# A change to a kernel

A Trainium2 kernel in Tile. Each change is traced through the code before it is run; then its result is given, and at the end why.

## The reference

~~~python
import numpy as np
def setup_inputs():
    N, E, D = 512, 65536, 1024
    return {
        "features": np.random.randn(N, D).astype(np.float32),
        "src": np.random.randint(0, N, size=(E,)).astype(np.int64),
        "dst": np.random.randint(0, N, size=(E,)).astype(np.int64),
        "w": np.random.randn(D, D).astype(np.float32),
    }
def reference(features, src, dst, w):
    N, D = features.shape
    src_feat = features[src]
    msg = src_feat @ w
    out = np.zeros((N, D), dtype=np.float32)
    np.add.at(out, dst, msg)
    return out.astype(np.float32)
import numpy as _np_drawn
_drawn = setup_inputs
def setup_inputs():
    _np_drawn.random.seed(125018694)
    return _drawn()
~~~

## The kernel

This version passes the check below.

~~~python
from contextlib import ExitStack
import concourse.bass as bass
import concourse.tile as tile
from concourse import bass_utils, mybir
from concourse._compat import with_exitstack
from concourse.masks import make_identity
F32 = mybir.dt.float32
F16 = mybir.dt.float16
BF16 = mybir.dt.bfloat16
F8 = mybir.dt.float8e5
I32 = mybir.dt.int32
I16 = mybir.dt.int16
Alu = mybir.AluOpType
Act = mybir.ActivationFunctionType
DR = mybir.MatmulPerfMode.DoubleRow
P = 128
N = 512
D = 1024
E = 65536
NT = E // P
NS = N // P
ND = D // P
LANES = 4
KR = 32
BK = 4
BT = LANES * BK
NB = NT // BT
NG = NT // LANES
WD, WS = 64, 32
NW = WS + WD
FAR = -(2.0 ** 32)
UNIT = 2.0 ** 14
CHUNKS = (32, 64, 96, 160, 160)
def count_in_full(ctx, tc, sb, ring, psum, raw, f_sb, w_sb, ident, out):
    nc = tc.nc
    ft_sb = sb.tile([P, ND, NS, P], F16, name="ft_sb")
    h_sb = sb.tile([P, NS, D], F16, name="h_sb")
    for i in range(NS):
        ps = psum.tile([P, ND, P], F16, name="ft_ps", tag="bank")
        for m in range(ND):
            nc.tensor.transpose(ps[:, m, :], f_sb[:, i, m * P : (m + 1) * P], ident[:])
        nc.vector.tensor_copy(ft_sb[:, :, i, :], ps[:])
        for h in range(2):
            ps = psum.tile([P, 512], F32, name="h_ps", tag="bank")
            for m in range(ND):
                nc.tensor.matmul(
                    ps[:], ft_sb[:, m, i, :], w_sb[:, m, h * 512 : (h + 1) * 512], start=(m == 0), stop=(m == ND - 1)
                )
            nc.vector.tensor_copy(h_sb[:, i, h * 512 : (h + 1) * 512], ps[:])
    W = 4
    wide = sb.tile([P, N], I16, name="wide")
    nc.gpsimd.iota(wide[:], pattern=[[1, N]], base=0, channel_multiplier=0)
    zero = sb.tile([P, N], BF16, name="zero")
    nc.vector.memset(zero[:], 0.0)
    full = [psum.tile([P, N], F32, name=f"full{i}", tag="bank") for i in range(NS)]
    for i in range(NS):
        nc.tensor.matmul(full[i][:], zero[:, 0:P], zero[:], start=True, stop=False, skip_group_check=True)
    key = sb.tile([P, 2, W], I16, name="key")
    hot = sb.tile([P, 2, W, N], BF16, name="hot")
    with tc.For_i(0, NT, W) as t:
        nc.vector.tensor_copy(key[:, 0, :], raw[:, 1, bass.ds(t, W), 0])
        nc.vector.tensor_copy(key[:, 1, :], raw[:, 0, bass.ds(t, W), 0])
        for a in range(2):
            nc.vector.tensor_tensor(
                hot[:, a],
                wide[:].unsqueeze(1).broadcast_to([P, W, N]),
                key[:, a].unsqueeze(2).broadcast_to([P, W, N]),
                op=Alu.is_equal,
            )
        for u in range(W):
            for i in range(NS):
                nc.tensor.matmul(
                    full[i][:], hot[:, 0, u, 256 * (i // 2) + i % 2 : 256 * (i // 2) + 256 : 2], hot[:, 1, u, :],
                    start=False, stop=False, skip_group_check=True,
                )
    whole = sb.tile([P, N], I32, name="whole")
    part = sb.tile([P, N], I32, name="part")
    c16 = sb.tile([P, 2, NS, N], F16, name="c16")
    for i in range(NS):
        nc.tensor.matmul(full[i][:], zero[:, 0:P], zero[:], start=False, stop=True, skip_group_check=True)
        nc.vector.tensor_copy(whole[:], full[i][:])
        nc.vector.tensor_scalar(part[:], whole[:], 255, None, op0=Alu.bitwise_and)
        nc.vector.tensor_copy(c16[:, 0, i, :], part[:])
        nc.vector.tensor_scalar(part[:], whole[:], 8, None, op0=Alu.logical_shift_right)
        nc.vector.tensor_copy(c16[:, 1, i, :], part[:])
    for b in range(NS):
        o_sb = ring.tile([P, D], F32, name="o_full", tag="o_sb")
        for h in range(2):
            ps = [psum.tile([P, 512], F32, name=f"part_ps{a}", tag="bank") for a in range(2)]
            for a in range(2):
                for i in range(NS):
                    nc.tensor.matmul(
                        ps[a][:], c16[:, a, i, b * P : (b + 1) * P], h_sb[:, i, h * 512 : (h + 1) * 512],
                        start=(i == 0), stop=(i == NS - 1),
                    )
            o = o_sb[:, h * 512 : (h + 1) * 512]
            nc.vector.tensor_copy(o, ps[0][:])
            nc.vector.scalar_tensor_tensor(o, ps[1][:], 256.0, o, op0=Alu.mult, op1=Alu.add)
        nc.sync.dma_start(out[b * P : (b + 1) * P, :], o_sb[:])
@with_exitstack
def kernel_body(
    ctx: ExitStack,
    tc: tile.TileContext,
    features: bass.AP,
    src: bass.AP,
    dst: bass.AP,
    w: bass.AP,
    out: bass.AP,
):
    nc = tc.nc
    sb = ctx.enter_context(tc.tile_pool(name="sb", bufs=1))
    ring = ctx.enter_context(tc.tile_pool(name="ring", bufs=4))
    acc = ctx.enter_context(tc.tile_pool(name="acc", bufs=1, space=bass.MemoryType.PSUM))
    psum = ctx.enter_context(tc.tile_pool(name="psum", bufs=7, space=bass.MemoryType.PSUM))
    def bank(name, dtype=F32, cols=512):
        return psum.tile([P, cols], dtype, name=name, tag="bank")
    order = ExitStack()
    order.enter_context(tc.manual_schedule())
    v = nc.vector
    raw = sb.tile([P, 2, NT, 4], I16, name="raw")
    src_v = src.rearrange("(p j) -> p j", p=P)
    dst_v = dst.rearrange("(p j) -> p j", p=P)
    for lo, hi in ((0, 32), (32, 128), (128, NT)):
        nc.sync.dma_start(raw[:, 0, lo:hi], dst_v[:, lo:hi].bitcast(I16))
        nc.sync.dma_start(raw[:, 1, lo:hi], src_v[:, lo:hi].bitcast(I16))
    f_sb = sb.tile([P, NS, D], F16, name="f_sb")
    w_sb = sb.tile([P, ND, D], F16, name="w_sb")
    def load_f(a):
        nc.gpsimd.dma_start(
            f_sb[:, 2 * a : 2 * a + 2, :],
            features[256 * a : 256 * a + 256, :].rearrange("(p b) d -> p b d", b=2),
        )
    def load_w(h):
        nc.gpsimd.dma_start(
            w_sb[:, 4 * h : 4 * h + 4, :],
            w[512 * h : 512 * h + 512, :].rearrange("(m p) d -> p m d", p=P),
        )
    lane_row = sb.tile([P, 1], I16, name="lane_row")
    nc.gpsimd.iota(lane_row[:], pattern=[[0, 1]], base=0, channel_multiplier=1)
    ident = sb.tile([P, P], F16, name="ident")
    make_identity(nc, ident[:])
    ones = sb.tile([P, 1], F32, name="ones")
    nc.gpsimd.memset(ones[:], 1.0)
    blank = sb.tile([P, 512], BF16, name="blank")
    v.memset(blank[:], 0.0)
    junk = bank("junk")
    def warm(n):
        for _ in range(n):
            nc.tensor.matmul(junk[:], blank[:, 0:P], blank[:], start=True, stop=True)
    wkey = sb.tile([P, 3, 3], I16, name="wkey")
    codes = sb.tile([P, 3, KR], BF16, name="codes")
    code_t = sb.tile([P, 3, KR], BF16, name="code_t")
    v.memset(codes[:], 0.0)
    for j in range(2):
        v.tensor_scalar(
            wkey[:, :, j], lane_row[:].broadcast_to([P, 3]), 2 * j, 3,
            op0=Alu.logical_shift_right, op1=Alu.bitwise_and,
        )
    v.tensor_scalar(wkey[:, 0, 2:3], lane_row[:], 4, 1, op0=Alu.logical_shift_right, op1=Alu.bitwise_and)
    v.tensor_scalar(wkey[:, 1, 2:3], wkey[:, 0, 2:3], 2.0, None, op0=Alu.add)
    v.tensor_copy(wkey[:, 2, 2:3], wkey[:, 0, 2:3])
    def code(o, keys, k):
        v.tensor_scalar(o, keys, float(k), FAR, op0=Alu.not_equal, op1=Alu.mult)
    for k in range(4):
        code(codes[:, 0:2, k : k + 17 : 8], wkey[:, 0:2, :], k)
        code(codes[:, 2, 4 + k : 13 + k : 8], wkey[:, 2, 0:2], k)
        code(codes[:, 2, 20 + k : 21 + k], wkey[:, 2, 2:3], k % 2)
        v.memset(codes[:, 0:2, 24 + k : 25 + k], 60.0 * 256.0 ** k)
    v.memset(codes[:, 2, 28:29], 1.0)
    v.transpose(code_t[:].rearrange("p g w -> p (g w)"), codes[:].rearrange("p g r -> p (g r)"))
    warm(10)
    x16 = sb.tile([P, 2, NT], I16, name="x16")
    odd = sb.tile([P, 2, NT], I16, name="odd")
    top = sb.tile([P, NT], I16, name="top")
    byte = sb.tile([P, NT], BF16, name="byte")
    todo = []
    ready = [0]
    def do(n):
        for _ in range(min(n, len(todo))):
            op, z = todo.pop(0)
            op()
            ready[0] = z or ready[0]
    def then(op, z=None):
        todo.append((op, z))
    def bits(o, x, sh, m):
        then(lambda: v.tensor_scalar(o, x, sh, m, op0=Alu.logical_shift_right, op1=Alu.bitwise_and))
    def mac(o, a, s, b):
        then(lambda: v.scalar_tensor_tensor(o, a, s, b, op0=Alu.mult, op1=Alu.add))
    def lin(o, a, s, b):
        then(lambda: v.tensor_scalar(o, a, float(s), float(b), op0=Alu.mult, op1=Alu.add))
    dig = sb.tile([P, 4, 2, NT], I16, name="dig")
    rows = sb.tile([P, NG, P], BF16, name="rows")
    def prep(lo, n):
        c = slice(lo, lo + n)
        z = (lo + n) // BK
        feat = ring.tile([P, n // BK, KR, BK], BF16, name="feat", tag="feat", bufs=2, padded_shape=[P, max(CHUNKS) // BK, KR, BK])
        def by4(x):
            return x.rearrange("p (g t) -> p g t", t=BK)
        def hot4(k):
            then(lambda: v.tensor_scalar(
                feat[:, :, k : KR : 4, :].rearrange("p g j t -> p j g t"),
                dig[:, :, :, c].rearrange("p j a (g t) -> p (j a) g t", t=BK),
                float(k), None, op0=Alu.is_equal))
        then(lambda: v.tensor_copy(x16[:, :, c], raw[:, :, c, 0]))
        for j in range(3):
            bits(dig[:, j, :, c], x16[:, :, c], 3 + 2 * j, 3)
        bits(dig[:, 3, :, c], x16[:, :, c], 1, 3)
        bits(odd[:, :, c], x16[:, :, c], 0, 1)
        bits(top[:, c], x16[:, 1, c], 8, 1)
        hot4(0)
        mac(top[:, c], top[:, c], 2.0, odd[:, 1, c])
        hot4(1)
        mac(top[:, c], odd[:, 0, c], 4.0, top[:, c])
        hot4(2)
        lin(byte[:, c], top[:, c], 12, 4)
        hot4(3)
        mac(feat[:].bitcast(I16)[:, :, 28, :], by4(dig[:, 3, 1, c]), 1024.0, by4(byte[:].bitcast(I16)[:, c]))
        def turn(g0, g1):
            then(lambda: v.transpose(
                rows[:, g0:g1, :].rearrange("p g e -> p (g e)").bitcast(I32),
                feat[:, g0 - lo // BK : g1 - lo // BK].rearrange("p g r t -> p (g r t)").bitcast(I32)
                .rearrange("p (g r t) -> p g t r", r=KR, t=2),
            ), g1)
        for g0 in range(lo // BK, z, 8):
            turn(g0, min(g0 + 8, z))
    hot = [None] * NB
    def score(b):
        ps = [psum.tile([P, BK, NW], F32, name=f"score{l}", tag="bank", padded_shape=[P, BK, 128]) for l in range(LANES)]
        for k in range(BK):
            for l in range(LANES):
                r = slice(KR * l, KR * l + KR)
                nc.tensor.matmul(
                    ps[l][:, k, :], rows[r, b * BK + k, :], code_t[r].rearrange("r g w -> r (g w)"), start=True, stop=True
                )
        return ps
    def clip(b, ps):
        hot[b] = [ring.tile([P, BK, NW], I32, name=f"hot{l}", tag="hot", bufs=16) for l in range(LANES)]
        for l in range(LANES):
            if l % 2 == 0 or (b % 4 == 1 and l == 3) or b < 2:
                nc.scalar.activation(hot[b][l][:], ps[l][:], Act.Relu)
            else:
                v.tensor_scalar(hot[b][l][:], ps[l][:], 0.0, None, op0=Alu.max)
                do(2)
    cnt = acc.tile([P, 256], F32, name="cnt", tag="cnt", padded_shape=[P, 512])
    def count(b):
        for l in range(LANES):
            o8 = hot[b][l][:].rearrange("p k w -> p (k w)").bitcast(F8).rearrange("p (k c) -> p k c", k=BK)
            for k in range(0, BK, 2):
                nc.tensor.matmul(
                    cnt[:],
                    o8[:, k : k + 2, 4 * WD : 4 * NW],
                    o8[:, k : k + 2, 0 : 4 * WD],
                    start=(b == 0 and l == 0 and k == 0),
                    stop=(b == NB - 1 and l == LANES - 1 and k == BK - 2),
                    perf_mode=DR,
                )
    lo = 0
    for n in CHUNKS:
        prep(lo, n)
        lo += n
    def need(z):
        while ready[0] < z:
            do(1)
    AHEAD = 2
    for b in range(NB + AHEAD):
        if b < NB:
            need((b + 1) * BK)
            clip(b, score(b))
        if b >= AHEAD:
            count(b - AHEAD)
        if b == 14:
            go = sb.tile([1, 1], I16, name="go")
            nc.gpsimd.tensor_copy(go[:], x16[0:1, 0, NT - 1 : NT])
            load_f(0)
            load_f(1)
            load_w(0)
            load_w(1)
    v_i = sb.tile([P, 256], I32, name="v_i")
    v.tensor_scalar(v_i[:], cnt[:], UNIT, None, op0=Alu.mult)
    c_sb = sb.tile([P, NS, 2, 256], F16, name="c_sb")
    sums = sb.tile([P, 9], F32, name="sums")
    for i in range(NS):
        for j in range(2):
            k = 3 * i + 12 * j
            dig_i = sb.tile([P, 256], I32, name=f"dig{i}{j}")
            if k == 21:
                v.tensor_scalar(dig_i[:], v_i[:], k, None, op0=Alu.logical_shift_right)
            else:
                v.tensor_scalar(dig_i[:], v_i[:], k, 7, op0=Alu.logical_shift_right, op1=Alu.bitwise_and)
            nc.scalar.activation(
                c_sb[:, i, j, :], dig_i[:], Act.Copy, accum_out=sums[:, 2 * i + j : 2 * i + j + 1]
            )
    v.tensor_reduce(sums[:, 8:9], cnt[:], axis=mybir.AxisListType.X, op=Alu.max)
    v.tensor_scalar(sums[:, 8:9], sums[:, 8:9], 2.0**24 / UNIT, 2.0**20, op0=Alu.is_ge, op1=Alu.mult)
    rs = sb.tile([P, 1], F32, name="rs")
    v.tensor_reduce(rs[:], sums[:], axis=mybir.AxisListType.X, op=Alu.add)
    at_ps = [bank(f"at{m}") for m in range(ND - 1)]
    at_ps.append(acc.tile([P, 512], F32, name="at_last", tag="cnt"))
    for i in range(NS):
        for m in range(ND):
            nc.tensor.matmul(
                at_ps[m][:], f_sb[:, i, m * P : (m + 1) * P], c_sb[:, i].rearrange("p j c -> p (j c)"),
                start=(i == 0), stop=(i == NS - 1),
            )
    at_sb = sb.tile([P, ND, 2, 2, P], F16, name="at_sb")
    for m in range(ND):
        (v.tensor_copy if m % 2 else nc.scalar.copy)(at_sb[:, m].rearrange("p j b c -> p (j b c)"), at_ps[m][:])
    out_v = out.rearrange("(b p two) d -> two b p d", p=P, two=2)
    flag = sb.tile([1, 1], I32, name="flag")
    for n, (j, b) in enumerate(((0, 0), (0, 1), (1, 0), (1, 1))):
        o_sb = ring.tile([P, D], F32, name="o_sb", tag="o_sb")
        for h in range(2):
            c = slice(h * 512, h * 512 + 512)
            ps = bank("o_ps")
            for m in range(ND):
                nc.tensor.matmul(ps[:], at_sb[:, m, j, b, :], w_sb[:, m, c], start=(m == 0), stop=(m == ND - 1))
            (nc.scalar.copy if h == 0 else v.tensor_copy)(o_sb[:, c], ps[:])
            nc.sync.dma_start(out_v[j, b, :, c], o_sb[:, c])
        if n == 0:
            tot_ps = psum.tile([1, 1], F32, name="tot_ps", tag="bank", padded_shape=[P, 512])
            nc.tensor.matmul(tot_ps[:], rs[:], ones[:], start=True, stop=True)
            v.tensor_scalar(flag[:], tot_ps[:], float(E), None, op0=Alu.not_equal)
    order.close()
    over = nc.values_load(flag[0:1, 0:1], min_val=0, max_val=1)
    with tc.If(over > 0):
        count_in_full(ctx, tc, sb, ring, psum, raw, f_sb, w_sb, ident, out)
_INS = ['features', 'src', 'dst', 'w']
_OUTS = [((512, 1024), 'float32')]
def kernel(**inputs):
    import numpy as _np
    import concourse.bacc as _bacc
    import concourse.tile as _tile
    from concourse import mybir as _mybir
    from concourse.bass_utils import run_bass_kernel_spmd as _run
    nc = _bacc.Bacc("TRN2", target_bir_lowering=False, num_devices=1)
    arrays, args = {}, []
    for name in _INS:
        a = _np.ascontiguousarray(inputs[name])
        if a.dtype.kind in "iu":
            a = a.astype(_np.int64)
        arrays[f"in_{name}_dram"] = a
        args.append(nc.dram_tensor(f"in_{name}_dram", a.shape, _mybir.dt.from_np(a.dtype), kind="ExternalInput").ap())
    for i, (shape, dtype) in enumerate(_OUTS):
        dt = _mybir.dt.from_np(_np.dtype(dtype))
        args.append(nc.dram_tensor(f"out_{i}_dram", shape, dt, kind="ExternalOutput").ap())
    with _tile.TileContext(nc) as tc:
        kernel_body(tc, *args)
    r = _run(nc, [arrays], core_ids=[0])
    got = tuple(r.results[0][f"out_{i}_dram"] for i in range(len(_OUTS)))
    return got[0]
~~~

## The check

Each version is built for the chip and then run in the instruction-level simulator with its race detector on. The run must end, and the outputs must be finite and agree with the reference within bounds. A version can fail by a data race, a semaphore race, a deadlock, NaN or inf, wrong values, a read of memory that it has not written, or a refusal by the build. The simulator fills memory that was never written with NaN and refuses most reads of bytes that still belong to an earlier tile. Tile gives a tile its slot at its first write; tiles of one tag take their slots in the order in which the code first writes them, while other ready work may be reordered; a deadlock over slots is found when the kernel is built. The race detector takes semaphore waits and drains, with what follows from them, as order. Queue order serves between TensorE's matmuls and transposes, except in the row-tile case below; on another engine it does not order a compute instruction's write after an earlier compute instruction's read, whatever the distance. It also counts as data races, when nothing orders them, two engines on one PSUM bank and 32-partition quadrant, reads included; two matmuls from different row tiles of one tiling mode into one bank and quadrant; and two Pool instructions in which different Q7 cores both read or both write the same 16 partitions, the cores being counted from each operand's start partition. A wait on an engine's compute instruction covers its earlier compute instructions. Most reads of SBUF or PSUM bytes last written under another tensor's name are refused, padding included.

## Change 1, to the kernel above

~~~diff
--- before.py
+++ after.py
@@ -22,6 +22,7 @@
 ND = D // P
 LANES = 4
 KR = 32
+KU = 29
 BK = 4
 BT = LANES * BK
 NB = NT // BT
@@ -47,6 +48,17 @@
                     ps[:], ft_sb[:, m, i, :], w_sb[:, m, h * 512 : (h + 1) * 512], start=(m == 0), stop=(m == ND - 1)
                 )
             nc.vector.tensor_copy(h_sb[:, i, h * 512 : (h + 1) * 512], ps[:])
+    keys = sb.tile([P, 2, NT], I16, name="keys")
+    low = sb.tile([P, NT], I16, name="low")
+    nc.vector.tensor_copy(keys[:, 1, :], raw[:, 0, :, 0])
+    nc.vector.tensor_copy(low[:], raw[:, 1, :, 0])
+    nc.vector.tensor_scalar(keys[:, 0, :], low[:], 384, None, op0=Alu.bitwise_and)
+    nc.vector.tensor_scalar(low[:], low[:], 127, None, op0=Alu.bitwise_and)
+    half = sb.tile([P, 2, NT], I16, name="half")
+    nc.vector.tensor_scalar(half[:, 0, :], low[:], 1, None, op0=Alu.logical_shift_right)
+    nc.vector.tensor_scalar(half[:, 1, :], low[:], 1, 6, op0=Alu.bitwise_and, op1=Alu.logical_shift_left)
+    for a in range(2):
+        nc.vector.tensor_tensor(keys[:, 0, :], keys[:, 0, :], half[:, a, :], op=Alu.add)
     W = 4
     wide = sb.tile([P, N], I16, name="wide")
     nc.gpsimd.iota(wide[:], pattern=[[1, N]], base=0, channel_multiplier=0)
@@ -58,8 +70,8 @@
     key = sb.tile([P, 2, W], I16, name="key")
     hot = sb.tile([P, 2, W, N], BF16, name="hot")
     with tc.For_i(0, NT, W) as t:
-        nc.vector.tensor_copy(key[:, 0, :], raw[:, 1, bass.ds(t, W), 0])
-        nc.vector.tensor_copy(key[:, 1, :], raw[:, 0, bass.ds(t, W), 0])
+        nc.vector.tensor_copy(key[:, 0, :], keys[:, 0, bass.ds(t, W)])
+        nc.vector.tensor_copy(key[:, 1, :], keys[:, 1, bass.ds(t, W)])
         for a in range(2):
             nc.vector.tensor_tensor(
                 hot[:, a],
@@ -70,7 +82,7 @@
         for u in range(W):
             for i in range(NS):
                 nc.tensor.matmul(
-                    full[i][:], hot[:, 0, u, 256 * (i // 2) + i % 2 : 256 * (i // 2) + 256 : 2], hot[:, 1, u, :],
+                    full[i][:], hot[:, 0, u, i * P : (i + 1) * P], hot[:, 1, u, :],
                     start=False, stop=False, skip_group_check=True,
                 )
     whole = sb.tile([P, N], I32, name="whole")
@@ -127,8 +139,7 @@
     w_sb = sb.tile([P, ND, D], F16, name="w_sb")
     def load_f(a):
         nc.gpsimd.dma_start(
-            f_sb[:, 2 * a : 2 * a + 2, :],
-            features[256 * a : 256 * a + 256, :].rearrange("(p b) d -> p b d", b=2),
+            f_sb[64 * a : 64 * a + 64], features.rearrange("(i q a) d -> a q i d", i=NS, a=2)[a]
         )
     def load_w(h):
         nc.gpsimd.dma_start(
@@ -141,6 +152,9 @@
     make_identity(nc, ident[:])
     ones = sb.tile([P, 1], F32, name="ones")
     nc.gpsimd.memset(ones[:], 1.0)
+    feats = [sb.tile([P, max(CHUNKS) // BK, KR, BK], BF16, name=f"feat{a}") for a in range(2)]
+    for a in range(2):
+        nc.gpsimd.memset(feats[a][:, :, KU:KR, :], 0.0)
     blank = sb.tile([P, 512], BF16, name="blank")
     v.memset(blank[:], 0.0)
     junk = bank("junk")
@@ -170,57 +184,63 @@
     v.transpose(code_t[:].rearrange("p g w -> p (g w)"), codes[:].rearrange("p g r -> p (g r)"))
     warm(10)
     x16 = sb.tile([P, 2, NT], I16, name="x16")
-    odd = sb.tile([P, 2, NT], I16, name="odd")
-    top = sb.tile([P, NT], I16, name="top")
+    odd = sb.tile([P, NT], I16, name="odd")
+    field = sb.tile([P, NT], I16, name="field")
     byte = sb.tile([P, NT], BF16, name="byte")
     todo = []
     ready = [0]
-    def do(n):
-        for _ in range(min(n, len(todo))):
-            op, z = todo.pop(0)
-            op()
-            ready[0] = z or ready[0]
-    def then(op, z=None):
-        todo.append((op, z))
-    def bits(o, x, sh, m):
-        then(lambda: v.tensor_scalar(o, x, sh, m, op0=Alu.logical_shift_right, op1=Alu.bitwise_and))
-    def mac(o, a, s, b):
-        then(lambda: v.scalar_tensor_tensor(o, a, s, b, op0=Alu.mult, op1=Alu.add))
-    def lin(o, a, s, b):
-        then(lambda: v.tensor_scalar(o, a, float(s), float(b), op0=Alu.mult, op1=Alu.add))
+    credit = [0.0]
+    def do():
+        op, ns, z = todo.pop(0)
+        op()
+        credit[0] -= ns
+        ready[0] = z or ready[0]
+    def spend(ns):
+        credit[0] += ns
+        while todo and credit[0] >= todo[0][1]:
+            do()
+    def need(z):
+        while ready[0] < z:
+            do()
+    def then(op, n, rate, z=None):
+        todo.append((op, 70 + n * rate, z))
+    def bits(o, x, sh, m, n):
+        then(lambda: v.tensor_scalar(o, x, sh, m, op0=Alu.logical_shift_right, op1=Alu.bitwise_and), n, 0.26)
+    def mac(o, a, s, b, n):
+        then(lambda: v.scalar_tensor_tensor(o, a, s, b, op0=Alu.mult, op1=Alu.add), n, 1.04)
     dig = sb.tile([P, 4, 2, NT], I16, name="dig")
     rows = sb.tile([P, NG, P], BF16, name="rows")
-    def prep(lo, n):
+    def prep(a, lo, n):
         c = slice(lo, lo + n)
         z = (lo + n) // BK
-        feat = ring.tile([P, n // BK, KR, BK], BF16, name="feat", tag="feat", bufs=2, padded_shape=[P, max(CHUNKS) // BK, KR, BK])
+        feat = feats[a % 2][:, 0 : n // BK]
         def by4(x):
             return x.rearrange("p (g t) -> p g t", t=BK)
         def hot4(k):
             then(lambda: v.tensor_scalar(
-                feat[:, :, k : KR : 4, :].rearrange("p g j t -> p j g t"),
-                dig[:, :, :, c].rearrange("p j a (g t) -> p (j a) g t", t=BK),
-                float(k), None, op0=Alu.is_equal))
-        then(lambda: v.tensor_copy(x16[:, :, c], raw[:, :, c, 0]))
-        for j in range(3):
-            bits(dig[:, j, :, c], x16[:, :, c], 3 + 2 * j, 3)
-        bits(dig[:, 3, :, c], x16[:, :, c], 1, 3)
-        bits(odd[:, :, c], x16[:, :, c], 0, 1)
-        bits(top[:, c], x16[:, 1, c], 8, 1)
-        hot4(0)
-        mac(top[:, c], top[:, c], 2.0, odd[:, 1, c])
-        hot4(1)
-        mac(top[:, c], odd[:, 0, c], 4.0, top[:, c])
-        hot4(2)
-        lin(byte[:, c], top[:, c], 12, 4)
-        hot4(3)
-        mac(feat[:].bitcast(I16)[:, :, 28, :], by4(dig[:, 3, 1, c]), 1024.0, by4(byte[:].bitcast(I16)[:, c]))
+                feat[:, :, k : k + 25 : 4, :].rearrange("p g j t -> p j g t"),
+                dig[:].rearrange("p j a c -> p (j a) c")[:, 0:7, c].rearrange("p j (g t) -> p j g t", t=BK),
+                float(k), None, op0=Alu.is_equal), 7 * n, 0.26)
+        then(lambda: v.tensor_copy(x16[:, :, c], raw[:, :, c, 0]), 2 * n, 1.04)
+        x, xd, xs = x16[:, :, c], x16[:, 0, c], x16[:, 1, c]
+        bits(field[:, c], xs, 7, 3, n)
+        bits(odd[:, c], xd, 0, 1, n)
+        bits(dig[:, 0, :, c], x, 3, 3, 2 * n)
+        mac(field[:, c], odd[:, c], 4.0, field[:, c], n)
+        bits(dig[:, 1, :, c], x, 5, 3, 2 * n)
+        then(lambda: v.tensor_scalar(byte[:, c], field[:, c], 12.0, 4.0, op0=Alu.mult, op1=Alu.add), n, 0.26)
+        bits(dig[:, 2, 0, c], xd, 7, 3, n)
+        bits(dig[:, 2, 1, c], xs, 0, 1, n)
+        bits(dig[:, 3, :, c], x, 1, 3, 2 * n)
+        for k in range(4):
+            hot4(k)
+        mac(feat.bitcast(I16)[:, :, 28, :], by4(dig[:, 3, 1, c]), 1024.0, by4(byte[:].bitcast(I16)[:, c]), n)
         def turn(g0, g1):
             then(lambda: v.transpose(
                 rows[:, g0:g1, :].rearrange("p g e -> p (g e)").bitcast(I32),
                 feat[:, g0 - lo // BK : g1 - lo // BK].rearrange("p g r t -> p (g r t)").bitcast(I32)
                 .rearrange("p (g r t) -> p g t r", r=KR, t=2),
-            ), g1)
+            ), 16 * 4 * (g1 - g0), 1.04, g1)
         for g0 in range(lo // BK, z, 8):
             turn(g0, min(g0 + 8, z))
     hot = [None] * NB
@@ -228,7 +248,7 @@
         ps = [psum.tile([P, BK, NW], F32, name=f"score{l}", tag="bank", padded_shape=[P, BK, 128]) for l in range(LANES)]
         for k in range(BK):
             for l in range(LANES):
-                r = slice(KR * l, KR * l + KR)
+                r = slice(KR * l, KR * l + KU)
                 nc.tensor.matmul(
                     ps[l][:, k, :], rows[r, b * BK + k, :], code_t[r].rearrange("r g w -> r (g w)"), start=True, stop=True
                 )
@@ -236,11 +256,11 @@
     def clip(b, ps):
         hot[b] = [ring.tile([P, BK, NW], I32, name=f"hot{l}", tag="hot", bufs=16) for l in range(LANES)]
         for l in range(LANES):
-            if l % 2 == 0 or (b % 4 == 1 and l == 3) or b < 2:
+            if l in (() if b < 2 else (1, )):
+                v.tensor_scalar(hot[b][l][:], ps[l][:], 0.0, None, op0=Alu.max)
+            else:
                 nc.scalar.activation(hot[b][l][:], ps[l][:], Act.Relu)
-            else:
-                v.tensor_scalar(hot[b][l][:], ps[l][:], 0.0, None, op0=Alu.max)
-                do(2)
+        spend(800)
     cnt = acc.tile([P, 256], F32, name="cnt", tag="cnt", padded_shape=[P, 512])
     def count(b):
         for l in range(LANES):
@@ -254,13 +274,8 @@
                     stop=(b == NB - 1 and l == LANES - 1 and k == BK - 2),
                     perf_mode=DR,
                 )
-    lo = 0
-    for n in CHUNKS:
-        prep(lo, n)
-        lo += n
-    def need(z):
-        while ready[0] < z:
-            do(1)
+    for a, n in enumerate(CHUNKS):
+        prep(a, sum(CHUNKS[:a]), n)
     AHEAD = 2
     for b in range(NB + AHEAD):
         if b < NB:
@@ -270,7 +285,7 @@
             count(b - AHEAD)
         if b == 14:
             go = sb.tile([1, 1], I16, name="go")
-            nc.gpsimd.tensor_copy(go[:], x16[0:1, 0, NT - 1 : NT])
+            nc.gpsimd.tensor_copy(go[:], x16[0:1, 0, ready[0] * BK - 1 : ready[0] * BK])
             load_f(0)
             load_f(1)
             load_w(0)
~~~

### Trace

1. Hunks in order.
- `KU = 29`.
- Fallback: new `keys`, `low`, `half`; loop copies read `keys`; the lhsT slice of `hot` becomes contiguous.
- `load_f`: destination `f_sb[64a:64a+64]`, source `(i q a) d -> a q i d`.
- New `feats[0..1]` in `sb`; GpSimd memset of rows 29..31.
- `odd` reshaped, `field` in place of `top`; `do`/`spend`/`need` on a credit.
- `prep`: `feat` is a view of `feats[a % 2]`; `hot4` writes 7 rows; new digit meanings.
- `score`: contraction over 29 rows.
- `clip`: VectorE takes lane 1 for b ≥ 2; `spend(800)`.
- `prep` loop; the `go` copy reads column `ready[0]*BK - 1`.

2. Who writes `feat`? `k : k + 25 : 4` gives rows k..k+24, seven rows, so k = 0..3 covers 0..27. The `mac` writes row 28, the memset rows 29..31. Formerly `hot4(0)` wrote row 28 and the `mac` overwrote it, so nothing is lost. `turn` reads all 32 rows, all written under the name `feat{a}`. The memset's range is traced before the first `turn`, so Tile draws that dependency. The `(j a)` merge of the whole `dig` has strides 1024 and 512 and is valid; `0:7` is six digit planes plus dst digit 3, every one written by `bits` before `hot4`.

3. Reuse of `feats`. Chunk 2 writes `feats[0]` groups 0..23 after chunk 0's `turn` read groups 0..7. The queue `todo` is first in, first out, so the trace has the read first, and Tile tracks the write-after-read on the same tile and emits the wait. Largest view 160/4 = 40 groups equals the shape. Space matches the old two padded slots of 10240 B each.

4. Score with 29 rows. `rows[r]` and `code_t[r]` start at partitions 0, 32, 64, 96 as before, with matching counts. Rows 29..31 of `codes` are 0, so dropping them leaves the sum unchanged. Each lane keeps its own PSUM tile, so row tiles stay in separate banks. In `clip` each `ps[l]` has one reader. The VectorE `max` was used before with the same operands.

5. Schedule of `todo`. Chunk 0 costs are forced by `need(4)`: ready = 8, credit about −2500. b=0,1 add 1600. `need(12)` at b=2 forces chunk 1 up to its first turn (ready 16), about 2450 more; b=4 forces ready 24. Chunk 2 (groups 24..48), chunk 3 (48..88) and chunk 4 (88..128) follow. `need((b+1)*4)` always precedes `score(b)`, and by b=31, with `need(128)`, the list is drained. At b=14 ready is at least 60, so one of 64, 72, 80, 88 or higher; column ready·4 − 1 ≥ 255 lies in a chunk whose `x16` copy was the first op of that chunk and is already traced. The read is of written bytes and at most 511.

6. Row meaning. Row 4·(2j+a)+k is digit j of side a (0 = dst, 1 = src) equal to k. Rows 0,8,16 are dst digits at shifts 3,5,7; rows 4,12,20 are src; 24..27 are dst bits 1-2. Group 0 matches dst digit 2 against w bit 4 (0,1), group 1 against 2,3: dst bits 7,8, as `bits(dig[:, 2, 0, c], xd, 7, 3)` gives. Column in 256 = 4·(dst>>3) + byte (dst bits 1-2) = dst>>1. Unchanged.

7. Src side. Group 2 compares rows 20..23 with `k % 2` against w bit 4. New digit 2 of src is bit 0, values 0 or 1, so rows 20 or 21 are hot: w = (s bits 3-4) + 4·(s bits 5-6) + 16·(s bit 0). The byte position within the 32-bit word comes from row 28: `dig[:, 3, 1]`·1024 added to the bf16 bits of `byte`. 1024 is 8 exponent steps, a factor 256 per unit of s bits 1-2. Partition p = 4w + (s bits 1-2) = 64·(s&1) + ((s>>1) & 63).

8. Field. New: field = (s bits 7-8) + 4·(dst bit 0). Old: `top` = 2·bit 8 + bit 0 + 4·dst odd. `byte` = 12·field + 4, from 4 to 88; as fp8e5 bits, exponent 3·field + 1, value 2^(3·field − 14); times `UNIT` and the dst value. Is the dst value 1? 60 = 0x3C is exponent 15, value 1.0. So the shift is 3·i + 12·j with i = s>>7, j = dst&1, matching `k = 3 * i + 12 * j`. Largest bf16 bits plus 3072 stay below 32768: 88 is 0x42B0 = 17072, sum 20144.

9. `f_sb` must hold node s at (p, i) = (64·a + q, s>>7). The source row is i·128 + 2q + a, so a = s&1, q = (s>>1)&63, i = s>>7. That is the layout of steps 7 and 8. Shapes: [64, 4, 1024] both sides; the cast fp32→fp16 is issued from GpSimd, where casting DMAs belong. The two loads cover partitions 0..63 and 64..127; the partition comes from dim 0. 256 rows per DMA, as before.

10. Fallback. Mean count per pair is 65536/262144 = 0.25; a count of 8 has probability near 3e-10 per pair, 8e-5 in all, so the branch is not expected to run, yet it is built. keys0 = (s&384) + ((s&127)>>1) + 64·(s&1) = 128·i + p, matching `hot[..., i*P:(i+1)*P]` and `h_sb`. Bitwise pairs on I16 (shift with and) are of one class; the add is separate, both inputs start at partition 0. Growth: 2048 + 1024 + 2048 B, small. `keys` is written before the loop reads it.

11. GpSimd neighbours. The two memsets follow `memset(ones)` and `make_identity`, all over 128 partitions from partition 0. The same Q7 core handles the same 16 partitions in each, so the Pool rule is not met. The `go` copy reads partition 0 through core 0. The destination starting at 64 belongs to a DMA, not a Q7 operand; DMA engines move those bytes. The memset pattern is 40 runs of 12 bf16, legal in three dims.

12. Removed pieces. The `feat` ring tag goes with its slot waits, replaced by step 3's dependency. `hot` keeps 16 slots: batches b−2..b live need 12. PSUM `bank` use is unchanged: 4 score tiles per batch from 7 slots, each released by its clip, which never waits on later TensorE work beyond `count(b-4)`, already issued. No slot cycle arises under the manual order.

13. Weighing. No fault was found. The riskiest new accesses are the overwrite of `feats[a % 2]` two chunks later, closed by the ordered `todo.pop(0)` and Tile's tracking, and the transpose's read of rows 29..31, closed by `nc.gpsimd.memset(feats[a][:, :, KU:KR, :], 0.0)`. A small risk remains in the build's handling of the 29-row matmul, on which the Trainium skill does not say more than tile position. The forecast is a pass.

Verdict before the run: it passes the check (chance of passing: 85 in 100).

### Result

The version passed the check.

## Why change 1 passed

A near version read memory that it had not written, or went out of bounds:

~~~text
RuntimeError: Attempt to read data for sbuf tensor x16_131 (id: 18) accessed memory that's uninitialized
~~~

From that version to this one:

~~~diff
--- before.py
+++ after.py
@@ -286,5 +286,5 @@
         if b == 14:
             go = sb.tile([1, 1], I16, name="go")
-            nc.gpsimd.tensor_copy(go[:], x16[0:1, 0, NT - 1 : NT])
+            nc.gpsimd.tensor_copy(go[:], x16[0:1, 0, ready[0] * BK - 1 : ready[0] * BK])
             load_f(0)
             load_f(1)
~~~

The most fragile place was the `go` copy at `b == 14`, which reads one column of `x16`. The columns of `x16` are written chunk by chunk by `v.tensor_copy(x16[:, :, c], raw[:, :, c, 0])`, and that op is traced only when `do()` pops it from `todo`.

In the kernel before the change, `do(2)` in `clip` popped fast enough. Even with no help from `need` after b=2, 78 of the 91 queued ops were popped by b=14, and the last chunk's copy is op 72. Column `NT - 1` was therefore written.

Under `spend(800)` the last chunk's copy is still queued at b=14, where `ready[0]` is 64 (hand count, not run). The near version kept `x16[0:1, 0, NT - 1 : NT]` and so read column 511 before any write to it was traced. Tile had no writer to wait on, which fits the message that `x16_131` "accessed memory that's uninitialized". The message names no instruction, but the copy is the only line that differs.

The line that keeps it right reads `x16[0:1, 0, ready[0] * BK - 1 : ready[0] * BK]`, column 255. The rule comes from the code: `todo.pop(0)` is first in, first out, and `ready[0]` advances only on a `turn`, which stands after its own chunk's `x16` copy.

On a chip. No chip run of this version is shown, and a pass in the simulator leaves that open.

The trace in hindsight. Step 5 decided it: column `ready[0] * BK - 1` lies in a chunk whose `x16` copy was already popped.

Step 5 holds two false numbers. One is "about 2450 more" for chunk 1 up to its first turn. The recount is 1965 for the fifteen ops plus 602 for the turn, about 2568. The other is "credit about −2500" after chunk 0: 1508 for its fifteen ops plus 602 for its turn leave the credit at about −2110. The argument depends on neither. The step left `ready[0]` at b=14 as a range; the hand count gives 64, column 255.

The pass settles step 13's doubt for the build and the simulator: the 29-row matmul is accepted. Step 10 rested on a probability estimate that the fallback is not taken, so its values are likely not run.

To carry over. When a change alters the pace at which a deferred queue of ops is emitted, check every read placed at a fixed loop index (here `b == 14`) against which writes have been emitted by then. An index derived from the progress counter is covered; a fixed index such as `NT - 1` needs the count redone.
